# PSUM accumulators of the MoE expert loop: one fixed pair each for the up and down projections, with the conditional ones zeroed in advance

A Trainium2 kernel in Tile, reviewed for correctness before it was run.

## The reference

~~~python
import jax, jax.numpy as jnp
from jax import lax
import numpy as np
D_MODEL = 1024
BATCH = 1
SEQ = 512
DEPTH = 1
MEM_LEN = 256
HG_HEADS = 4
HG_KEY_DIM = 128
HG_VAL_DIM = 128
HG_CHUNK = 64
HG_QK = HG_HEADS * HG_KEY_DIM
HG_V = HG_HEADS * HG_VAL_DIM
SB_HEADS = 8
SB_HEAD_DIM = 64
SB_W = SB_HEADS * SB_HEAD_DIM
SB_BLOCK = 128
XA_HEADS = 4
XA_HEAD_DIM = D_MODEL // XA_HEADS
XA_W = XA_HEADS * XA_HEAD_DIM
N_GROUPS = 4
EXPERTS_PER_GROUP = 4
N_EXPERTS = N_GROUPS * EXPERTS_PER_GROUP
TOP_K_INNER = 2
EXPERT_FF = 512
IN_SPLITS = (HG_QK, HG_QK, HG_V, HG_V, SB_W, SB_W, SB_W, D_MODEL, D_MODEL)
N_IN = HG_QK * 2 + HG_V * 2 + SB_W * 3 + D_MODEL * 2
LN_EPS = 1e-5
RMS_EPS = 1e-6
DN_ALPHA = (2 * DEPTH) ** 0.25
DN_BETA = (8 * DEPTH) ** -0.25
kernel_name = "hybrid_hgrn2_stickbreaking_hmoe_deepnorm"
def layer_norm(x, g, b):
    xf = x.astype(jnp.float32)
    mu = jnp.mean(xf, axis=-1, keepdims=True)
    xc = xf - mu
    var = jnp.mean(xc * xc, axis=-1, keepdims=True)
    y = xc * lax.rsqrt(var + LN_EPS) * g.astype(jnp.float32) + b.astype(jnp.float32)
    return y.astype(x.dtype)
def hgrn2_branch(q, f_logit, i, g, lb, norm_g):
    B, S, _ = q.shape
    nc = S // HG_CHUNK
    f32 = jnp.float32
    def heads(t, d):
        t = t.astype(f32).reshape(B, nc, HG_CHUNK, HG_HEADS, d)
        return t.transpose(1, 0, 3, 2, 4)
    lbf = lb.astype(f32)
    forget = lbf + (1.0 - lbf) * jax.nn.sigmoid(f_logit.astype(f32))
    log_f = heads(jnp.log(forget), HG_KEY_DIM)
    kh = heads(1.0 - forget, HG_KEY_DIM)
    qh = heads(q, HG_KEY_DIM)
    vh = heads(i, HG_VAL_DIM)
    causal = jnp.tril(jnp.ones((HG_CHUNK, HG_CHUNK), dtype=bool))
    def step(state, xs):
        qc, kc, vc, lfc = xs
        b = jnp.cumsum(lfc, axis=-2)
        rel = b[:, :, :, None, :] - b[:, :, None, :, :]
        decay = jnp.exp(jnp.where(causal[:, :, None], rel, -jnp.inf))
        scores = jnp.einsum('bhtd,bhsd,bhtsd->bhts', qc, kc, decay)
        out = (jnp.einsum('bhts,bhsv->bhtv', scores, vc)
               + jnp.einsum('bhtd,bhdv->bhtv', qc * jnp.exp(b), state))
        b_last = b[:, :, -1:, :]
        new_state = (jnp.exp(b_last[:, :, 0, :, None]) * state
                     + jnp.einsum('bhsd,bhsv->bhdv', kc * jnp.exp(b_last - b), vc))
        return new_state, out
    s0 = jnp.zeros((B, HG_HEADS, HG_KEY_DIM, HG_VAL_DIM), f32)
    _, o = lax.scan(step, s0, (qh, kh, vh, log_f))
    o = o.transpose(1, 0, 3, 2, 4).reshape(B, S, HG_HEADS, HG_VAL_DIM)
    o = o * lax.rsqrt(jnp.mean(o * o, axis=-1, keepdims=True) + RMS_EPS) * norm_g.astype(f32)
    gate = jax.nn.silu(g.astype(f32)).reshape(B, S, HG_HEADS, HG_VAL_DIM)
    return (o * gate).reshape(B, S, HG_V).astype(q.dtype)
def stick_breaking_branch(q, k, v):
    B, S, _ = q.shape
    def heads(t):
        return t.reshape(B, S, SB_HEADS, SB_HEAD_DIM).transpose(0, 2, 1, 3)
    qh, kh, vh = heads(q), heads(k), heads(v)
    scale = SB_HEAD_DIM ** -0.5
    outs = []
    for blk in range(S // SB_BLOCK):
        t0 = blk * SB_BLOCK
        t1 = t0 + SB_BLOCK
        z = jnp.einsum('bhtd,bhsd->bhts', qh[:, :, t0:t1], kh[:, :, :t1]).astype(jnp.float32) * scale
        before = jnp.arange(t1)[None, :] < (t0 + jnp.arange(SB_BLOCK))[:, None]
        log_keep = jnp.where(before, jax.nn.log_sigmoid(-z), 0.0)
        shifted = jnp.pad(log_keep[..., 1:], ((0, 0), (0, 0), (0, 0), (0, 1)))
        tail = lax.cumsum(shifted, axis=3, reverse=True)
        weights = jnp.where(before, jnp.exp(jax.nn.log_sigmoid(z) + tail), 0.0)
        outs.append(jnp.einsum('bhts,bhsd->bhtd', weights.astype(vh.dtype), vh[:, :, :t1]))
    o = jnp.concatenate(outs, axis=2)
    return o.transpose(0, 2, 1, 3).reshape(B, S, SB_W)
def memory_cross_attention(h, mem, wq, wk, wv, wo):
    B, S, _ = h.shape
    M = mem.shape[1]
    q = (h @ wq).reshape(B, S, XA_HEADS, XA_HEAD_DIM)
    k = (mem @ wk).reshape(B, M, XA_HEADS, XA_HEAD_DIM)
    v = (mem @ wv).reshape(B, M, XA_HEADS, XA_HEAD_DIM)
    s = jnp.einsum('bshd,bmhd->bhsm', q, k).astype(jnp.float32) * (XA_HEAD_DIM ** -0.5)
    p = jax.nn.softmax(s, axis=-1).astype(v.dtype)
    o = jnp.einsum('bhsm,bmhd->bshd', p, v).reshape(B, S, XA_W)
    return o @ wo
def hierarchical_moe(h, wg, bg, we, be, w1, w3, w2):
    B, S, D = h.shape
    T = B * S
    hf = h.reshape(T, D)
    g_prob = jax.nn.softmax((hf @ wg).astype(jnp.float32) + bg.astype(jnp.float32), axis=-1)
    g_top, g_idx = lax.top_k(g_prob, 1)
    e_logits = ((hf @ we).astype(jnp.float32) + be.astype(jnp.float32)).reshape(T, N_GROUPS, EXPERTS_PER_GROUP)
    sel_idx = jnp.broadcast_to(g_idx[:, :, None], (T, 1, EXPERTS_PER_GROUP))
    in_group = jnp.take_along_axis(e_logits, sel_idx, axis=1)[:, 0]
    e_prob = jax.nn.softmax(in_group, axis=-1)
    e_top, e_idx = lax.top_k(e_prob, TOP_K_INNER)
    gate_w = g_top * (e_top / jnp.sum(e_top, axis=-1, keepdims=True))
    expert_ids = g_idx * EXPERTS_PER_GROUP + e_idx
    combine = jnp.einsum('tk,tke->te', gate_w,
                         jax.nn.one_hot(expert_ids, N_EXPERTS, dtype=jnp.float32)).astype(hf.dtype)
    y = jnp.zeros_like(hf)
    for e in range(N_EXPERTS):
        hidden = jax.nn.silu(hf @ w1[e]) * (hf @ w3[e])
        y = y + combine[:, e:e + 1] * (hidden @ w2[e])
    return y.reshape(B, S, D)
def setup_inputs(seed: int = 0) -> dict:
    key = jax.random.key(seed)
    ks = jax.random.split(key, 32)
    f32 = jnp.float32
    def nrm(k, shape, scale):
        return jax.random.normal(k, shape, f32) * scale
    def gain(k, shape):
        return jnp.ones(shape, f32) + 0.02 * jax.random.normal(k, shape, f32)
    return {
        "x": nrm(ks[0], (BATCH, SEQ, D_MODEL), 1.0),
        "mem": nrm(ks[1], (BATCH, MEM_LEN, D_MODEL), 1.0),
        "ln_in_g": gain(ks[2], (D_MODEL,)),
        "ln_in_b": nrm(ks[3], (D_MODEL,), 0.02),
        "w_in": nrm(ks[4], (DEPTH, D_MODEL, N_IN), D_MODEL ** -0.5),
        "hg_lb_logits": nrm(ks[5], (DEPTH + 1, HG_QK), 0.1),
        "hg_norm_g": gain(ks[6], (DEPTH, HG_VAL_DIM)),
        "w_branch_a": nrm(ks[7], (DEPTH, HG_V, D_MODEL), HG_V ** -0.5 * DN_BETA),
        "w_branch_b": nrm(ks[8], (DEPTH, SB_W, D_MODEL), SB_W ** -0.5 * DN_BETA),
        "w_mix_out": nrm(ks[9], (DEPTH, D_MODEL, D_MODEL), D_MODEL ** -0.5 * DN_BETA),
        "ln1_g": gain(ks[10], (DEPTH, D_MODEL)),
        "ln1_b": nrm(ks[11], (DEPTH, D_MODEL), 0.02),
        "xa_wq": nrm(ks[12], (DEPTH, D_MODEL, XA_W), D_MODEL ** -0.5),
        "xa_wk": nrm(ks[13], (DEPTH, D_MODEL, XA_W), D_MODEL ** -0.5),
        "xa_wv": nrm(ks[14], (DEPTH, D_MODEL, XA_W), D_MODEL ** -0.5 * DN_BETA),
        "xa_wo": nrm(ks[15], (DEPTH, XA_W, D_MODEL), XA_W ** -0.5 * DN_BETA),
        "ln2_g": gain(ks[16], (DEPTH, D_MODEL)),
        "ln2_b": nrm(ks[17], (DEPTH, D_MODEL), 0.02),
        "router_wg": nrm(ks[18], (DEPTH, D_MODEL, N_GROUPS), D_MODEL ** -0.5),
        "router_bg": nrm(ks[19], (DEPTH, N_GROUPS), 0.01),
        "router_we": nrm(ks[20], (DEPTH, D_MODEL, N_EXPERTS), D_MODEL ** -0.5),
        "router_be": nrm(ks[21], (DEPTH, N_EXPERTS), 0.01),
        "moe_w1": nrm(ks[22], (DEPTH, N_EXPERTS, D_MODEL, EXPERT_FF), D_MODEL ** -0.5),
        "moe_w3": nrm(ks[23], (DEPTH, N_EXPERTS, D_MODEL, EXPERT_FF), D_MODEL ** -0.5),
        "moe_w2": nrm(ks[24], (DEPTH, N_EXPERTS, EXPERT_FF, D_MODEL), EXPERT_FF ** -0.5 * DN_BETA),
        "ln3_g": gain(ks[25], (DEPTH, D_MODEL)),
        "ln3_b": nrm(ks[26], (DEPTH, D_MODEL), 0.02),
    }
def reference(x, mem, ln_in_g, ln_in_b, w_in, hg_lb_logits, hg_norm_g, w_branch_a, w_branch_b,
              w_mix_out, ln1_g, ln1_b, xa_wq, xa_wk, xa_wv, xa_wo, ln2_g, ln2_b,
              router_wg, router_bg, router_we, router_be, moe_w1, moe_w3, moe_w2, ln3_g, ln3_b):
    lower_bounds = jnp.cumsum(jax.nn.softmax(hg_lb_logits.astype(jnp.float32), axis=0), axis=0)
    split_at = list(np.cumsum(IN_SPLITS)[:-1])
    h = layer_norm(x, ln_in_g, ln_in_b)
    for l in range(DEPTH):
        proj = h @ w_in[l]
        q_hg, f_hg, i_hg, g_hg, q_sb, k_sb, v_sb, gate_a, gate_b = jnp.split(proj, split_at, axis=-1)
        y_a = hgrn2_branch(q_hg, f_hg, i_hg, g_hg, lower_bounds[l], hg_norm_g[l]) @ w_branch_a[l]
        y_b = stick_breaking_branch(q_sb, k_sb, v_sb) @ w_branch_b[l]
        merged = jax.nn.sigmoid(gate_a) * y_a + jax.nn.sigmoid(gate_b) * y_b
        h = layer_norm(DN_ALPHA * h + merged @ w_mix_out[l], ln1_g[l], ln1_b[l])
        h = layer_norm(DN_ALPHA * h + memory_cross_attention(h, mem, xa_wq[l], xa_wk[l], xa_wv[l], xa_wo[l]),
                       ln2_g[l], ln2_b[l])
        moe_out = hierarchical_moe(h, router_wg[l], router_bg[l], router_we[l], router_be[l],
                                   moe_w1[l], moe_w3[l], moe_w2[l])
        h = layer_norm(DN_ALPHA * h + moe_out, ln3_g[l], ln3_b[l])
    return h
_drawn_inputs = setup_inputs
def setup_inputs(seed=0):
    import zlib
    import numpy as np
    out = dict(_drawn_inputs(seed))
    spreads = {}
    factors = {'hg_lb_logits': 4.735,
     'hg_norm_g': 27.669,
     'router_bg': 22.019,
     'router_be': 34.094,
     'ln3_g': 21.811,
     'ln3_b': 21.869}
    for name, (base, spread) in spreads.items():
        noise = np.random.default_rng([zlib.crc32(name.encode()), seed]).standard_normal(out[name].shape)
        drawn = base * np.exp(spread * noise) if base else spread * noise
        out[name] = __import__('jax').numpy.asarray(drawn.astype(out[name].dtype))
    for name, factor in factors.items():
        out[name] = (out[name] * factor).astype(out[name].dtype)
    return out
~~~

## The kernel before

This version read memory that it had not written, or went out of bounds:

~~~text
RuntimeError: Attempt to read data for psum tensor I-5385_acc_5386 (id: 252) accessed memory that's potentially conflicting with
  - I-5141_acc_5142 (line 113, id: 240)
~~~

Parts that the change does not touch are left out, as marked.

~~~python
from contextlib import ExitStack
import concourse.bass as bass
import concourse.tile as tile
from concourse import mybir
from concourse._compat import with_exitstack
F32 = mybir.dt.float32
F32R = mybir.dt.float32r
BF = mybir.dt.bfloat16
I8 = mybir.dt.int8
I32 = mybir.dt.int32
AF = mybir.ActivationFunctionType
ALU = mybir.AluOpType
AX = mybir.AxisListType
P = 128
T = 512
NT = 4
D = 1024
ALPHA = 2.0 ** 0.25
WARM = 14
class Weights:
    def __init__(self, nc, ahead):
        self.nc, self.ahead = nc, ahead
# ... lines 23 to 40 left out
    def load(self):
        while self.raw_free and self.loaded < len(self.src):
            ap, buf = self.src[self.loaded], self.raw_free.pop(0)
            self.nc.sync.dma_start(buf.rearrange("p (k n) -> p k n", n=ap.shape[-1]), ap)
            self.raw[self.loaded] = buf
            self.loaded += 1
    def prepare(self, upto):
        while self.split <= min(upto, self.limit, len(self.src) - 1):
            j = self.split
            if not self.out_free:
                return
            hi, lo = self.own[j] = self.out_free.pop(0)
            raw = self.raw.pop(j)
            self.nc.scalar.copy(hi, raw)
            eng = self.nc.gpsimd if j in self.other else self.nc.vector
# ... lines 56 to 66 left out
    def done(self, j):
        if j in self.plain:
            self.raw_free.append(self.raw.pop(j))
            self.load()
            return
        del self.parts[j]
        out = self.own.pop(j)
        if out is not self.kept:
            self.out_free.append(out)
# ... lines 76 to 79 left out
def tile_kernel(ctx, tc, x, mem, ln_in_g, ln_in_b, w_in, hg_lb_logits, hg_norm_g, w_branch_a, w_branch_b,
# ... lines 81 to 84 left out
    pp = ctx.enter_context(tc.tile_pool(name="pp", bufs=1))
    ps = ctx.enter_context(tc.tile_pool(name="ps", bufs=4, space=bass.MemoryType.PSUM))
# ... lines 87 to 89 left out
    W = Weights(nc, 2)
# ... lines 91 to 111 left out
    def acc():
        return ps.tile([P, 512], F32, tag="acc", name=nc.get_next_instruction_name() + "_acc")
    def msp():
        return ps.tile([P, 512], F32, tag="ms", name=nc.get_next_instruction_name() + "_ms")
    def slot(i, shape, dt=F32, name=None):
        return pp.tile(shape, dt, tag=f"slot{i}", name=name)
    def work(name, shape, dt=F32, bufs=2):
        return pp.tile(shape, dt, tag=name, bufs=bufs, name=nc.get_next_instruction_name() + name)
    xres = pp.tile([P, NT, D], F32, tag="xres", name="xres")
# ... lines 121 to 123 left out
    gb_in = pp.tile([P, 2, D], F32, tag="gb", name="gb_in")
    for i, v in enumerate((ln_in_g, ln_in_b)):
        nc.sync.dma_start(gb_in[:, i], row_bcast(v, D))
    def load_gb(g, b):
        t = pp.tile([P, 2, D], F32, tag="gb", name=nc.get_next_instruction_name() + "gb")
# ... lines 129 to 131 left out
    raws = pp.tile([P, 4, 1024], F32, name="raws")
    def out_tile(i):
        t = pp.tile([P, 2, 1024], F32R, tag=f"out{i}", name=nc.get_next_instruction_name() + "_out")
# ... lines 135 to 141 left out
    ident = pp.tile([P, P], F32, name="ident")
# ... lines 143 to 145 left out
    mhalf = pp.tile([P, 16], F32, name="mhalf")
# ... lines 147 to 201 left out
    def natural(qs, xh, xl, evac, tiles=range(NT), before=None):
        accs = [acc() for t in tiles]
        for qi, j in enumerate(qs):
            if before:
# ... lines 206 to 213 left out
    def natural_major(qss, xh, xl, evac, before=None):
        for t in range(NT):
            if before:
                before(t)
            for c, qs in enumerate(qss):
                a = acc()
                for qi, j in enumerate(qs):
                    piece(a, qi, len(qs), W.get(j), lambda k: xh(k, t), lambda k: xl(k, t))
# ... lines 222 to 226 left out
    def trans(qs, xh, xl, evac, n=T):
        accs = [acc() for m in range(4)]
        for qi, j in enumerate(qs):
            wh, wl = W.get(j)
# ... lines 231 to 239 left out
    def trans_major(qs, xh, xl, evac):
        ws = [W.get(j) for j in qs]
        for m in range(4):
            a = acc()
            for qi, (wh, wl) in enumerate(ws):
                for kk in range(2):
# ... lines 246 to 258 left out
    V = slot(4, [P, NT, 512], name="hgV")
# ... lines 260 to 266 left out
    def meet(t, qs, parts):
        first = t not in V_acc
        if first:
            V_acc[t] = [acc(), 24]
        for q in qs:
            for x, w in parts:
# ... lines 273 to 279 left out
    HH, LH, HL = (0, 0), (1, 0), (0, 1)
# ... lines 281 to 311 left out
    lbl = pp.tile([P, 2, 4], F32, name="lbl")
    for r in range(2):
        nc.gpsimd.dma_start(lbl[:, r], hg_lb_logits[r].rearrange("(h p) -> p h", p=P))
    hgc = pp.tile([P, 3 * P], F32, name="hgc")
# ... lines 316 to 335 left out
    lb = pp.tile([P, 8], F32, name="lb")
    lbm = pp.tile([P, 4], F32, name="lbm")
# ... lines 338 to 344 left out
    FF = slot(5, [P, 4, T], name="hgF")
    K = slot(7, [P, 4, T], name="hgK")
    Q = slot(8, [P, 4, T], name="hgQ")
    ST = slot(9, [P, 4, 4, P], name="hgST")
# ... lines 349 to 363 left out
    G = slot(10, [P, NT, 512], name="hgG")
    wx = pp.tile([P, 2, T], F32, name="wx")
    sbk = pp.tile([P, 2, T + 1], F32, name="sbk")
    oTa_h = oTa_l = None
    def hgrn():
# ... lines 369 to 439 left out
        tc_ = pp.tile([P, 16], F32, name="tchunk")
# ... lines 441 to 444 left out
        S = None
        for c in range(4):
# ... lines 447 to 460 left out
            if c < 3:
# ... lines 462 to 473 left out
                S = S2
# ... lines 475 to 489 left out
    QS = pp.tile([P, 2, 4, T], F32R, tag="xres", name="sbQ")
    VS = slot(13, [P, NT, 512], name="sbV")
# ... lines 492 to 510 left out
    KS = [slot(11, [P, 4, T], F32R, name="sbK0"), pp.tile([P, 4, T], F32R, tag="out3", name="sbK1")]
# ... lines 512 to 520 left out
    Y = [pp.tile([P, 4, T], F32, tag="gb", name="ya0"), None]
# ... lines 522 to 526 left out
    def stick():
# ... lines 528 to 578 left out
        for i in range(len(items) + 2):
# ... lines 580 to 587 left out
            for e in range(2):
                if 1 <= i <= len(items):
                    turn(e, items[i - 1][1], wts.pop((i - 1, e)))
                    yield 1.2
    begin(stick())
# ... lines 593 to 602 left out
    xres = pp.tile([P, NT, D], F32, tag="xres", name="xres1")
# ... lines 604 to 613 left out
    def split_merged():
        while merged:
            h, l, g = merged.pop()
            for (hi, x), (lo, _) in zip(turned(h, g), turned(l, g)):
                split(hi, lo, x)
# ... lines 619 to 648 left out
    KX = [slot(i, [P, 2, 4, 256], F32R, name=f"KX{i}") for i in (5, 6)]
    VX = [slot(i, [P, 2, 2, 512], F32R, name=f"VX{i}") for i in (13, 8)]
# ... lines 651 to 676 left out
    PT = {}
# ... lines 678 to 698 left out
    def turn(h, tp):
        if tp == 0:
            xt[h] = [msp(), msp()]
        x = ex.pop((h, tp))
        for u in range(2):
            t = 2 * tp + u
# ... lines 705 to 749 left out
    rw = pp.tile([P, 8, 20], F32, name="rw")
    nc.gpsimd.dma_start(rw[:, :, 0:4], router_wg[0].rearrange("(k p) n -> p k n", p=P))
    nc.gpsimd.dma_start(rw[:, :, 4:20], router_we[0].rearrange("(k p) n -> p k n", p=P))
    rbias = pp.tile([P, 20], F32, name="rbias")
    nc.gpsimd.dma_start(rbias[:, 0:4], row_bcast(router_bg, 4))
    nc.gpsimd.dma_start(rbias[:, 4:20], row_bcast(router_be, 16))
    gb_p = pp.tile([P, 2, 8], F32, name="gb_p")
# ... lines 757 to 768 left out
    st2 = pp.tile([P, NT, 2, 6], F32, name="st2")
# ... lines 770 to 772 left out
    wgb = pp.tile([P, 8, 2, 20], F32, name="wgb")
    rcon = pp.tile([P, 2, 20], F32, name="rcon")
    wsum = []
    def route_consts():
        ones = wsum.pop()
        p = msp()
        nc.tensor.matmul(p[:, 0:40], ones[:, 0:P], ones[:, P:], start=True, stop=True)
# ... lines 780 to 825 left out
    NE = 16
# ... lines 827 to 831 left out
    C = take([5, 2, NT, NE], BF)
# ... lines 833 to 867 left out
    def route_logits(t):
        mv = mvs[t]
        L = logits[:, t].rearrange("p j k -> p (j k)")
# ... lines 871 to 874 left out
    def route_choose(ts):
        L, R = logits[:, ts], rank[:, ts]
        n = L.shape[1]
        A = work("w2k", [P, n, 5, 4, 4], bufs=5)
# ... lines 879 to 921 left out
    def gather0(t, q):
        if t == 1:
            xg0.append(acc())
        for k in range(4):
            nc.tensor.matmul(xg0[q][:, k * P:(k + 1) * P], by_chunk(xres[:, t])[:, 4 * q + k], oh0[t],
# ... lines 927 to 991 left out
            ts = slice(t // 2 * 2, t + 1)
            route_choose(ts)
        yield 2
        if t > 0:
            route_place(ts)
        route_base(t)
        if t == 1:
            yield 1
            route_told(ts)
    def ev_wo(c, t, a):
        residual(1)(t, a)
        mvs[t] = ln_stats(xres[:, t], st2[:, t])
        if t < NT - 1:
            ring([t])
        if t < NT - 1:
            begin(route_second(t), 2)
    iota16 = take([NE], where=1)
    nc.gpsimd.iota(iota16, pattern=[[1, NE]], base=0, channel_multiplier=0, allow_small_or_imprecise_dtypes=True)
    blk = wgb.rearrange("p k a n -> p (k a n)")[:, 0:4 * NE * 3].rearrange("p (a e b) -> p a e b", a=4, e=NE)
    nth = take([8], where=1)
    nc.gpsimd.iota(nth, pattern=[[1, 8]], base=1, channel_multiplier=0, allow_small_or_imprecise_dtypes=True)
    listed = take([2, 8], where=1)
    more = take([10], I32, where=1)
    natural_major([q_wo[1]], oc(0), oc(1), ev_wo, before=lambda t: begin(route_first(t), 2))
    for i in range(4):
        r = pp.tile([P, 2, D], F32, tag=f"out{i}", name=f"ringout{i}")
        W.buffers([r[:, 0], r[:, 1]])
    gather0(1, 0)
    finish()
    t = NT - 1
    route_in(t, 1)
    gather0(1, 1)
    route_scores(t, 1)
    gather0(0, 0)
    gather0(0, 1)
    route_fold(t)
    W.buffers([xres[:, 0]])
    gather0(2, 0)
    gather0(2, 1)
    normalise(xres[:, t], mvs[t], gb2)
    nc.scalar.dma_start(x2d[t * P:(t + 1) * P], xres[:, t])
    route_logits(t)
    route_choose(slice(t, t + 1))
    route_place(slice(t, t + 1))
    gather0(3, 0)
    gather0(3, 1)
    xgT = slot(3, [P, 2, 8, P], name="xgT")
    for q in range(2):
        (nc.scalar.copy, nc.vector.tensor_copy)[q](xgT[:, 0, 4 * q:4 * q + 4],
                                                   xg0[q].rearrange("p (k n) -> p k n", n=P))
    W.buffers([xres[:, 1]])
    ev, bv, fl, cum = (blk[:, i] for i in range(4))
    nc.gpsimd.iota(ev, pattern=[[1, NE], [0, 3]], base=0, channel_multiplier=0, allow_small_or_imprecise_dtypes=True)
    nc.gpsimd.iota(bv, pattern=[[0, NE], [P, 3]], base=P, channel_multiplier=0, allow_small_or_imprecise_dtypes=True)
    f1, c1 = fl.rearrange("p a b -> p (a b)"), cum.rearrange("p a b -> p (a b)")
    def count_tokens():
        p = counts[0] = msp()
        for t in range(NT):
            nc.tensor.matmul(p[:, 0:NE], ones_b, Mb[:, t], start=t == 0, stop=t == NT - 1)
        nc.vector.tensor_copy(tally, p[:, 0:NE])
    counts = [None]
    def count_blocks():
        nc.vector.tensor_tensor(fl, counts[0][:, 0:NE, None].to_broadcast([P, NE, 3]), bv, op=ALU.is_gt)
        nc.vector.tensor_reduce(cum[:, 0, 0:1], f1, op=ALU.add, axis=AX.X)
        nc.vector.tensor_copy(more[:, 8:9], cum[:, 0, 0:1])
    def list_blocks():
        nc.vector.tensor_tensor_scan(c1, f1, f1, 0.0, ALU.add, ALU.bypass)
        w, hit = (scratch[0][:, i * 512:i * 512 + 384].rearrange("p (a b) -> p a b", a=8) for i in range(2))
        nc.vector.tensor_tensor(hit, c1[:, None, :].to_broadcast([P, 8, 48]),
                                nth[:, :, None].to_broadcast([P, 8, 48]), op=ALU.is_equal)
        nc.vector.tensor_tensor(hit, hit, f1[:, None, :].to_broadcast([P, 8, 48]), op=ALU.mult)
        for i, v in enumerate((ev, bv)):
            nc.vector.tensor_tensor(w, hit, v.rearrange("p a b -> p (a b)")[:, None, :].to_broadcast([P, 8, 48]),
                                    op=ALU.mult)
            nc.vector.tensor_reduce(listed[:, i], w, op=ALU.add, axis=AX.X)
    def more_blocks():
        n = nc.values_load(more[0:1, 8:9], min_val=0, max_val=7)
        with tc.If(n > 0):
            list_blocks()
            with tc.For_i(0, n):
                one_block()
    def scatter(y, idx):
        nc.gpsimd.indirect_dma_start(out=yd[:, :], out_offset=bass.IndirectOffsetOnAxis(ap=idx, axis=0),
                                     in_=y, in_offset=None, bounds_check=T - 1,
                                     oob_is_err=False, compute_op=ALU.add)
    def one_block():
        nc.vector.tensor_copy(more[:, 0:1], listed[:, 0, 0:1])
        e = nc.sync.value_load(more[0:1, 0:1], min_val=0, max_val=NE - 1)
        eq = pp.tile([P, NE], F32, name="ob_eq", tag="rtL", bufs=2)
        nc.vector.tensor_scalar(eq, iota16, listed[:, 0, 0:1], None, op0=ALU.is_equal)
        xo, xoT, *g2 = scratch
        t3 = xo[:, 0:3 * NT * 2 * NE].rearrange("p (k t r e) -> p k t r e", k=3, t=NT, r=2)
        po = work("ob64", [P, 64], bufs=1)
        nc.vector.tensor_tensor(t3[:, 0].rearrange("p t r e -> p r t e"), pm,
                                eq[:, None, None, :].to_broadcast([P, 2, NT, NE]), op=ALU.mult)
        nc.vector.tensor_reduce(po[:, 0:4], t3[:, 0], op=ALU.add, axis=AX.XY)
        nc.vector.tensor_scalar(po[:, 0:4], po[:, 0:4], listed[:, 1, 0:1], None, op0=ALU.subtract)
        cb = work("oh2", [P, NT, 5], BF, bufs=1)
        for i, n in ((0, 2), (2, 3)):
            for k in range(n):
                nc.vector.tensor_tensor(t3[:, k].rearrange("p t r e -> p r t e"), C[:, i + k],
                                        eq[:, None, None, :].to_broadcast([P, 2, NT, NE]), op=ALU.mult)
            for k in range(n):
                nc.vector.tensor_reduce(po[:, 16:20], t3[:, k], op=ALU.add, axis=AX.XY)
                nc.vector.tensor_copy(cb[:, :, i + k], po[:, 16:20])
        oh = xoT[:, 0:NT * P // 2].bitcast(BF).rearrange("p (t n) -> p t n", t=NT)
        for t in range(NT):
            nc.vector.tensor_scalar(oh[:, t], slots_b, po[:, t:t + 1], None, op0=ALU.is_equal)
        p = msp()
        for t in range(NT):
            nc.tensor.matmul(p[:, 0:5], oh[:, t], cb[:, t], start=t == 0, stop=t == NT - 1)
        ix = work("obx", [P, 1], I32, bufs=1)
        nc.vector.tensor_reduce(po[:, 8:9], p[:, 0:2], op=ALU.add, axis=AX.X)
        nc.vector.tensor_scalar(ix[:, 0:1], po[:, 8:9], 4096.0, None, op0=ALU.add)
        nc.vector.tensor_reduce(po[:, 4:5], p[:, 2:5], op=ALU.add, axis=AX.X)
        nc.gpsimd.memset(xo, 0.0)
        nc.gpsimd.indirect_dma_start(out=xo, out_offset=None, in_=x2d[:, :],
                                     in_offset=bass.IndirectOffsetOnAxis(ap=ix[:, 0:1], axis=0),
                                     bounds_check=T - 1, oob_is_err=False)
        for q in range(2):
            p = acc()
            for i in range(4):
                nc.tensor.transpose(p[:, i * P:(i + 1) * P], xo[:, (4 * q + i) * P:(4 * q + i + 1) * P], ident)
            nc.scalar.copy(xoT[:, q * 512:(q + 1) * 512], p)
        n = 0
        def fetch(src):
            nonlocal n
            w = g2[n % 2]
            n += 1
            nc.sync.dma_start(w.rearrange("p (k n) -> p k n", n=src.shape[-1]), src)
            return w
        def dyn(w, r0, r1):
            return w[0, bass.ds(e, 1), r0:r1].rearrange("e (k p) n -> p (e k) n", p=P)
        hs = []
        for w in (moe_w1, moe_w3):
            a = acc()
            for q in range(4):
                b = fetch(dyn(w, 2 * q * P, (2 * q + 2) * P))
                for kk in range(2):
                    k = 2 * q + kk
                    nc.tensor.matmul(a, xoT[:, k * P:(k + 1) * P], b[:, kk * 512:(kk + 1) * 512], start=k == 0,
                                     stop=k == 7)
            hs.append(a)
        h, ht = xo[:, 0:T], xo[:, T:]
        nc.scalar.activation(h, hs[0], AF.Silu)
        nc.vector.tensor_tensor(h, h, hs[1], op=ALU.mult)
        p = msp()
        for i in range(4):
            nc.tensor.transpose(p[:, i * P:(i + 1) * P], h[:, i * P:(i + 1) * P], ident)
        nc.scalar.copy(ht, p)
        a = [acc(), acc()]
        for k in range(4):
            b = fetch(dyn(moe_w2, k * P, (k + 1) * P))
            for j in range(2):
                nc.tensor.matmul(a[j], ht[:, k * P:(k + 1) * P], b[:, j * 512:(j + 1) * 512], start=k == 0, stop=k == 3)
        for j in range(2):
            nc.scalar.activation(xoT[:, j * 512:(j + 1) * 512], a[j], AF.Copy, scale=po[:, 4:5])
        scatter(xoT, ix[:, 0:1])
        nx = work("ob64", [P, 64], bufs=1)
        nc.vector.tensor_copy(nx[:, 0:14].rearrange("p (a b) -> p a b", a=2), listed[:, :, 1:8])
        nc.vector.tensor_copy(listed[:, :, 0:7], nx[:, 0:14].rearrange("p (a b) -> p a b", a=2))
    told = msp()
    route_base(t)
    route_told(slice(2, 4))
    one_hots()
    def tell():
        count_tokens()
        sums(told[:, 0:NE], [(r, t, k) for r, t in all_rt for k in range(2)])
        nc.vector.tensor_scalar(gidx, told[:, 0:NE], 4096.0, None, op0=ALU.add)
        gather(1)
        yield 1
        W.buffers([xres[:, 2], xres[:, 3]])
        count_blocks()
        nc.vector.tensor_copy(tok, told[:, 0:NE])
        yield 0.5
        yield from route_gates()
    def tell_gates():
        yield 0.5
        yield from route_gates_rest()
        yield 2
        sums(told[:, NE:2 * NE], [(r, t, k) for r, t in all_rt for k in range(2, 5)])
        nc.vector.tensor_copy(gate, told[:, NE:2 * NE])
        yield 1
        for i, (s0, n) in enumerate(((0, 64), (64, 32), (96, 32))):
            for k in range(0, P, n):
                nc.tensor.matmul(told[k:k + n, (i + 2) * NE:(i + 3) * NE], ident[:, s0:s0 + n], gate, start=True, stop=True)
        nc.vector.tensor_copy(gates_at, told[:, 2 * NE:5 * NE].rearrange("p (a e) -> p a e", e=NE))
    gbr = pp.tile([P, 2, D], F32, tag="gb", name="ringgb")
    ys = [gbr[:, 0], wx.rearrange("p a n -> p (a n)")]
    scratch = []
    def turn_in(e):
        xg = by_chunk(gbr[:, 1])
        for q in range(2):
            p = msp()
            for i in range(4):
                nc.tensor.transpose(p[:, i * P:(i + 1) * P], xg[:, 4 * q + i], ident)
            (nc.scalar.copy, nc.vector.tensor_copy)[q](xgT[:, e % 2, 4 * q:4 * q + 4],
                                                       p.rearrange("p (k n) -> p k n", n=P))
    begin(tell(), 2)
    hT, beyond = {}, {}
    def further(e, part):
        n = beyond[e]
        with tc.If(n > 64):
            part(0)
            with tc.If(n > 96):
                part(1)
    def up(e):
        x, a, b = xgT[:, e % 2], acc(), acc()
        ws = []
        for q, js in enumerate(q_up[e]):
            ws.append([W.get(j) for j in js])
            for k in range(2):
                c = 2 * q + k
                for i, w in enumerate(reversed(ws[q])):
                    nc.tensor.matmul(a[64 * i:64 * i + 64], x[:, c, 0:64], w[:, k * 512:(k + 1) * 512], start=c == 0,
                                     stop=c == 7)
            tick()
        if e == 0:
            finish()
        beyond[e] = nc.tensor.value_load(tally[0:1, e:e + 1], min_val=0, max_val=T)
        def part(g):
            for c in range(8):
                for i in range(4):
                    o = c % 2 * 512 + i % 2 * 256
                    nc.tensor.matmul(b[32 * i:32 * i + 32, 256 * g:256 * g + 256],
                                     x[:, c, 64 + 32 * g:96 + 32 * g], ws[c // 2][i // 2][:, o:o + 256],
                                     start=c == 0, stop=c == 7)
        further(e, part)
        for js in q_up[e]:
            for j in js:
                W.done(j)
        h = work("w2k", [P, T], bufs=5)
        for s, gated, other in ((slice(0, 64), a[64:128], a[0:64]), (slice(64, 128), b[0:64], b[64:128])):
            nc.scalar.activation(h[s], gated, AF.Silu)
            nc.vector.tensor_tensor(h[s], h[s], other, op=ALU.mult)
        return h
    def turn_hidden(e, h, p=None):
        p = p or msp()
        for i in range(4):
            nc.tensor.transpose(p[:, i * P:(i + 1) * P], h[:, i * P:(i + 1) * P], ident)
        x = work("w2k", [P, T], bufs=5)
        nc.vector.tensor_copy(x, p)
        hT[e] = x.rearrange("p (k n) -> p k n", n=P)
    def down(e):
        x, a, b = hT.pop(e), acc(), acc()
        ws = [W.get(j) for j in q_w2[e]]
        for k, w in enumerate(ws):
            for n in range(2):
                nc.tensor.matmul(a[64 * n:64 * n + 64], x[:, k, 0:64], w[:, n * 512:(n + 1) * 512], start=k == 0,
                                 stop=k == 3)
            tick()
        def part(g):
            for k, w in enumerate(ws):
                s = slice(64 + 32 * (k // 2), 96 + 32 * (k // 2))
                for i in range(4):
                    nc.tensor.matmul(b[32 * i:32 * i + 32, 256 * g:256 * g + 256], x[:, 2 * g + k % 2, s],
                                     w[:, 256 * i:256 * i + 256], start=k == 0, stop=k == 3)
        further(e, part)
        for j in q_w2[e]:
            W.done(j)
        finish()
        y = ys[e % 2]
        for n in range(2):
            s = slice(64 * n, 64 * n + 64)
            nc.scalar.activation(y[0:64, n * 512:(n + 1) * 512], a[s], AF.Copy, scale=gates_at[s, 0, e:e + 1])
        for i in range(4):
            s, c = slice(32 * i, 32 * i + 32), slice(256 * i, 256 * i + 256)
            nc.scalar.activation(y[64:96, c], b[s, 0:256], AF.Copy, scale=gates_at[s, 1, e:e + 1])
            nc.vector.tensor_scalar(y[96:128, c], b[s, 256:512], gates_at[s, 2, e:e + 1], None, op0=ALU.mult)
        return y
    for e in range(NE - 1):
        h = up(e)
        turn_in(e + 1)
        if e + 2 < NE:
            gather(e + 2)
        if e == 13:
            scratch.extend(W.raw_free.pop() for i in range(4))
            more_blocks()
            W.buffers(scratch)
        if e == 0:
            begin(tell_gates())
        if e > 0:
            scatter(down(e - 1), gidx[:, e - 1:e])
        turn_hidden(e, h)
    own, os, yh, yl, zs, gs, free = {}, {}, {}, {}, {}, {}, []
    def owners(iota_t, e):
        own[e] = work("w2k", [P, T], F32R, bufs=5)
        nc.vector.tensor_scalar(own[e], iota_t, tok[:, e:e + 1], None, op0=ALU.is_equal)
    def last_loads():
        assert W.loaded == len(W.src)
        r = next(i for i in rings if all(any(b is f for f in W.raw_free) for b in rings[i]))
        free.extend(b for b in W.raw_free if not any(b is h for h in rings[r]))
        iota_t = free.pop()[:, 0:T]
        nc.gpsimd.iota(iota_t, pattern=[[1, T]], base=-4096, channel_multiplier=0,
                       allow_small_or_imprecise_dtypes=True)
        for e in (NE - 2, NE - 1):
            owners(iota_t, e)
        for i, v in enumerate((ln3_g, ln3_b)):
            gs[i] = free.pop()
            nc.gpsimd.dma_start(gs[i], row_bcast(v, D))
        return r
    def load_tiles(ts):
        for t in ts:
            zs[t] = free.pop()
            nc.gpsimd.dma_start(zs[t], yd[t * P:(t + 1) * P])
    def parts(e, y, room):
        b = slot(room, [P, 2, 2, T], F32R, name=f"yg{e}")
        yh[e], yl[e] = b[:, 0], b[:, 1]
        for n in range(2):
            split(yh[e][:, n], yl[e][:, n], y[:, n * T:(n + 1) * T])
    def combine(e, t, o, start, stop):
        for n in range(2):
            nc.tensor.matmul(o[n], own[e][:, t * P:(t + 1) * P], yh[e][:, n], start=start, stop=False)
            nc.tensor.matmul(o[n], own[e][:, t * P:(t + 1) * P], yl[e][:, n], start=False, stop=stop)
    def begin_tile(t):
        os[t] = [acc(), acc()] if t % 2 else [msp(), msp()]
        combine(NE - 2, t, os[t], True, False)
    h = up(NE - 1)
    r = last_loads()
    load_tiles(range(NT))
    parts(NE - 2, down(NE - 2), r)
    turn_hidden(NE - 1, h)
    begin_tile(0)
    begin_tile(1)
    parts(NE - 1, down(NE - 1), 3)
    st = pp.tile([P, NT, 8], F32, name="st3")
    sq = free.pop(0)
    ys = [free.pop(0) for t in range(NT)]
    halves = [slice(n * T, (n + 1) * T) for n in range(2)]
    def from_memory(t):
        for n in range(2):
            nc.tensor.matmul(os[t][n], ident, zs[t][:, halves[n]], start=False, stop=False)
    def sums_vector(t):
        bn = work("bnst", [P, 2, 6])
        for n in range(2):
            nc.vector.bn_stats(bn[:, n], os[t][n])
        nc.vector.bn_aggr(st[:, t, 2:4], bn.rearrange("p a b -> p (a b)"))
        nc.gpsimd.tensor_scalar(st[:, t, 4:5], st[:, t, 3:4], 1e-5, None, op0=ALU.add)
        rsqrt(st[:, t, 5:6], st[:, t, 4:5])
    def totals(t):
        for n in range(2):
            zn = zs[t][:, halves[n]]
            if t == 2:
                nc.scalar.activation(zn, os[t][n], AF.Copy, accum_out=st[:, t, n:n + 1])
            else:
                nc.vector.scalar_tensor_tensor(zn, os[t][n], 1.0, zn, op0=ALU.mult, op1=ALU.add,
                                               accum_out=st[:, t, n:n + 1])
    def mean(t):
        s = st[:, t]
        nc.vector.tensor_scalar(s[:, 2:3], s[:, 0:1], s[:, 1:2], -1.0 / D, op0=ALU.add, op1=ALU.mult)
    def deviation(t):
        s = st[:, t]
        nc.scalar.activation(sq, zs[t], AF.Square, bias=s[:, 2:3], accum_out=s[:, 3:4])
        nc.gpsimd.tensor_scalar(s[:, 4:5], s[:, 3:4], 1.0 / D, 1e-5, op0=ALU.mult, op1=ALU.add)
        rsqrt(s[:, 5:6], s[:, 4:5])
    def centred(t):
        op = ALU.subtract if t == 0 else ALU.add
        if t:
            nc.vector.scalar_tensor_tensor(ys[t], zs[t], st[:, t, 2:3], gs[0], op0=op, op1=ALU.mult)
        else:
            for n in range(2):
                nc.vector.scalar_tensor_tensor(ys[t][:, halves[n]], os[t][n], st[:, t, 2:3], gs[0][:, halves[n]],
                                               op0=op, op1=ALU.mult)
    def scaled(t, h):
        nc.scalar.mul(ys[t][:, h], ys[t][:, h], st[:, t, 5:6])
        nc.gpsimd.tensor_tensor(ys[t][:, h], ys[t][:, h], gs[1][:, h], op=ALU.add)
        nc.sync.dma_start(out[t * P:(t + 1) * P, h], ys[t][:, h])
    def shifted(t, parts):
        for h in parts:
            nc.vector.scalar_tensor_tensor(ys[t][:, h], ys[t][:, h], st[:, t, 5:6], gs[1][:, h], op0=ALU.mult,
                                           op1=ALU.add)
            nc.sync.dma_start(out[t * P:(t + 1) * P, h], ys[t][:, h])
    from_memory(0)
    combine(NE - 1, 0, os[0], False, True)
    combine(NE - 1, 1, os[1], False, True)
    begin_tile(2)
    from_memory(2)
    combine(NE - 1, 2, os[2], False, True)
    sums_vector(0)
    centred(0)
    scaled(0, slice(0, D))
    totals(2)
    totals(1)
    begin_tile(3)
    combine(NE - 1, 3, os[3], False, True)
    mean(1)
    deviation(1)
    centred(1)
    mean(2)
    deviation(2)
    centred(2)
    totals(3)
    mean(3)
    scaled(1, halves[0])
    shifted(1, [halves[1]])
    deviation(3)
    shifted(2, [slice(0, D)])
    centred(3)
    shifted(3, halves)
_INS = ['x', 'mem', 'ln_in_g', 'ln_in_b', 'w_in', 'hg_lb_logits', 'hg_norm_g', 'w_branch_a', 'w_branch_b',
        'w_mix_out', 'ln1_g', 'ln1_b', 'xa_wq', 'xa_wk', 'xa_wv', 'xa_wo', 'ln2_g', 'ln2_b', 'router_wg',
        'router_bg', 'router_we', 'router_be', 'moe_w1', 'moe_w3', 'moe_w2', 'ln3_g', 'ln3_b']
_OUTS = [((1, 512, 1024), 'float32')]
def kernel(**inputs):
    import numpy as _np
    import concourse.bacc as _bacc
    import concourse.tile as _tile
    from concourse import mybir as _mybir
    from concourse.bass_utils import run_bass_kernel_spmd as _run
    nc = _bacc.Bacc("TRN2", target_bir_lowering=False, num_devices=1)
    arrays, args = {}, []
    for name in _INS:
        a = _np.ascontiguousarray(inputs[name])
        arrays[f"in_{name}_dram"] = a
        args.append(nc.dram_tensor(f"in_{name}_dram", a.shape, _mybir.dt.from_np(a.dtype), kind="ExternalInput").ap())
    for i, (shape, dtype) in enumerate(_OUTS):
        dt = _mybir.dt.from_np(_np.dtype(dtype))
        args.append(nc.dram_tensor(f"out_{i}_dram", shape, dt, kind="ExternalOutput").ap())
    with _tile.TileContext(nc) as tc:
        tile_kernel(tc, *args)
    r = _run(nc, [arrays], core_ids=[0])
    got = tuple(r.results[0][f"out_{i}_dram"] for i in range(len(_OUTS)))
    return got[0]
~~~

## The change

The expert loop multiplies 64 token slots always and two further groups of 32 only when an expert has that many tokens, so the second accumulator of `up` and of `down` may go unwritten in a trip and yet be read. The change allocates both accumulator pairs once, before the loop, and clears the two conditional ones with a vector memset. Every expert then reuses the same banks, so a read of a skipped group finds zeros or an earlier expert's finite sums. Those rows are neutralised by their gate and by the out-of-range scatter index.

~~~diff
--- before.py
+++ after.py
@@ -1188,16 +1188,19 @@
             (nc.scalar.copy, nc.vector.tensor_copy)[q](xgT[:, e % 2, 4 * q:4 * q + 4],
                                                        p.rearrange("p (k n) -> p k n", n=P))
     begin(tell(), 2)
     hT, beyond = {}, {}
+    sums_up, sums_down = [acc(), acc()], [acc(), acc()]
+    for z in (sums_up[1], sums_down[1]):
+        nc.vector.memset(z, 0.0)
     def further(e, part):
         n = beyond[e]
         with tc.If(n > 64):
             part(0)
             with tc.If(n > 96):
                 part(1)
     def up(e):
-        x, a, b = xgT[:, e % 2], acc(), acc()
+        x, (a, b) = xgT[:, e % 2], sums_up
         ws = []
         for q, js in enumerate(q_up[e]):
             ws.append([W.get(j) for j in js])
             for k in range(2):
@@ -1232,9 +1235,9 @@
         x = work("w2k", [P, T], bufs=5)
         nc.vector.tensor_copy(x, p)
         hT[e] = x.rearrange("p (k n) -> p k n", n=P)
     def down(e):
-        x, a, b = hT.pop(e), acc(), acc()
+        x, (a, b) = hT.pop(e), sums_down
         ws = [W.get(j) for j in q_w2[e]]
         for k, w in enumerate(ws):
             for n in range(2):
                 nc.tensor.matmul(a[64 * n:64 * n + 64], x[:, k, 0:64], w[:, n * 512:(n + 1) * 512], start=k == 0,
~~~

## The check

The check is the build for the chip, then a run in the instruction-level simulator with its race detector on. The run must end, and the outputs must be finite and agree with the reference within bounds. The ways it can end:

A. it passes
B. a data race: two accesses to the same memory (SBUF, PSUM or DRAM) that nothing orders, a PSUM bank conflict among them
C. a semaphore race: a wait that different increments can meet, or an increment or clear that is not ordered with a wait and can change what the wait sees
D. deadlock or hang: instructions wait on each other for ever, whether the build finds the cycle, the simulator stops, or the run times out
E. NaN or inf turns up in an output or on the way
F. wrong values: finite, but they differ from the reference by more than the check allows
G. a read of memory that was never written or still holds another tile's data, or an access out of bounds
H. the build refuses the kernel: no space, an operand or instruction that the hardware rules do not allow, or a check of the builder such as low-precision accumulation
I. the chip stops the program with an error

## The review, before the run

**The earlier fault.** `b` was a fresh `acc()` in each trip, written only inside `further(e, part)` and read unconditionally, for example by `nc.scalar.activation(h[s], gated, AF.Silu)` with `gated` equal to `b[0:64]`. With the branches skipped, the read met bytes that still belonged to another tile. Now `sums_up[1]` and `sums_down[1]` are written by `nc.vector.memset(z, 0.0)` over the whole bank and stay the same tiles for all 16 experts. That read is closed.

**PSUM banks.** The pool `ps` has `bufs=4` and two tags, `acc` and `ms`, so it fills all 8 banks, four per tag. `sums_up` and `sums_down` are four `acc` tiles. The two memsets take two slots, the first matmul of `up(0)` takes the third, and that of `down(0)` takes the fourth.

A tile gives its slot back only after its last accessor. For `sums_up` that is the read in `up(NE - 1)`; for `sums_down` it is the read in `down(NE - 1)`. From `down(0)` until `up(15)` no `acc` slot is free.

**Other users of `acc` in that span.**
- `gather0` takes two for `xg0`. They are read into `xgT` before the loop, so they are released in time.
- `turn_in`, `turn_hidden`, `told` and `count_tokens` use `msp()` and are not affected.
- `begin_tile(1)` takes two after `up(15)`. `sums_up` is finished by then, so this fits.
- `begin_tile(3)` takes two after `down(15)`. This fits as well.
- `one_block` does not fit. At `e == 13` the loop calls `more_blocks()`, which traces `one_block()` under `tc.If(n > 0)` and `tc.For_i(0, n)`. Its body calls `p = acc()` twice, then `a = acc()` for each of `moe_w1` and `moe_w3` with both kept in `hs`, then `a = [acc(), acc()]`.

The body is traced whatever `n` is at run time. Its first transpose into `p` needs a fifth `acc` slot while four are held.

The held slots come free only after work written later: `up(14)` and `up(15)` for one pair, `down(12)` to `down(15)` for the other. That work cannot run inside the `If`, which is scheduled as one unit. It cannot easily move ahead of it either.

So the block waits for a release behind itself. In the old code each `up` and `down` released its pair in the same trip, so `one_block` found slots.

**Accumulation flags.** `a` is written in two 64-partition halves, each opened by `start=c == 0` or `start=k == 0`. `b` is written per 32-partition quadrant. `part(1)` clears the bits of a quadrant whose `part(0)` columns are already complete, and by the Trainium skill's PSUM page such a start clears bits and not data. This is safe.

**Stale columns of `b`.** A skipped group keeps zeros or finite sums of an earlier expert. The rows appear to be scaled by a zero gate and to carry an index past `T - 1`, which `bounds_check=T - 1, oob_is_err=False` drops. No NaN path is visible.

**Order across trips.** `up(e + 1)` overwrites `sums_up` after the Silu and multiply of `up(e)` have read it. This is a write after read on one tile, which Tile orders. It costs overlap but not correctness.

**Operand rules.** The memset is a float32 VectorE write to PSUM, which is allowed. Shapes and slices are unchanged.

**Least trust.** The `acc()` calls in `one_block`, reached at `e == 13` with all four `acc` slots held by tiles that are used again afterwards. The slot cycle should be found while the kernel is built.

Chances: A 8%, B 2%, C 1%, D 79%, E 1%, F 2%, G 3%, H 4%, I 0%.

Forecast: D

## The result

The version deadlocked.

~~~text
DeadlockException: Deadlock detected!
Tile I-8092_acc_8093 (needed by I-8019, BassTileConditionalBlock from kernel.py::1069) is waiting for a slot of tag 'acc' of pool 'ps' (bufs=4); all of that tag's slots are held by I-5383_acc_5384, I-5385_acc_5386, I-5387_acc_5388, I-5389_acc_5390.
If the tiles on a line above must be live at the same time, raise bufs= for their tag or give some of them another tag.
  line 1413, in kernel: with _tile.TileContext(nc) as tc:
~~~

## The repair

A later version passed the same check. Against the failing version:

~~~diff
--- before.py
+++ after.py
@@ -1103,49 +1103,48 @@
         ix = work("obx", [P, 1], I32, bufs=1)
         nc.vector.tensor_reduce(po[:, 8:9], p[:, 0:2], op=ALU.add, axis=AX.X)
         nc.vector.tensor_scalar(ix[:, 0:1], po[:, 8:9], 4096.0, None, op0=ALU.add)
         nc.vector.tensor_reduce(po[:, 4:5], p[:, 2:5], op=ALU.add, axis=AX.X)
         nc.gpsimd.memset(xo, 0.0)
         nc.gpsimd.indirect_dma_start(out=xo, out_offset=None, in_=x2d[:, :],
                                      in_offset=bass.IndirectOffsetOnAxis(ap=ix[:, 0:1], axis=0),
                                      bounds_check=T - 1, oob_is_err=False)
         for q in range(2):
-            p = acc()
+            p = sums_up[q]
             for i in range(4):
                 nc.tensor.transpose(p[:, i * P:(i + 1) * P], xo[:, (4 * q + i) * P:(4 * q + i + 1) * P], ident)
             nc.scalar.copy(xoT[:, q * 512:(q + 1) * 512], p)
         n = 0
         def fetch(src):
             nonlocal n
             w = g2[n % 2]
             n += 1
             nc.sync.dma_start(w.rearrange("p (k n) -> p k n", n=src.shape[-1]), src)
             return w
         def dyn(w, r0, r1):
             return w[0, bass.ds(e, 1), r0:r1].rearrange("e (k p) n -> p (e k) n", p=P)
         hs = []
-        for w in (moe_w1, moe_w3):
-            a = acc()
+        for w, a in zip((moe_w1, moe_w3), sums_down):
             for q in range(4):
                 b = fetch(dyn(w, 2 * q * P, (2 * q + 2) * P))
                 for kk in range(2):
                     k = 2 * q + kk
                     nc.tensor.matmul(a, xoT[:, k * P:(k + 1) * P], b[:, kk * 512:(kk + 1) * 512], start=k == 0,
                                      stop=k == 7)
             hs.append(a)
         h, ht = xo[:, 0:T], xo[:, T:]
         nc.scalar.activation(h, hs[0], AF.Silu)
         nc.vector.tensor_tensor(h, h, hs[1], op=ALU.mult)
         p = msp()
         for i in range(4):
             nc.tensor.transpose(p[:, i * P:(i + 1) * P], h[:, i * P:(i + 1) * P], ident)
         nc.scalar.copy(ht, p)
-        a = [acc(), acc()]
+        a = sums_up
         for k in range(4):
             b = fetch(dyn(moe_w2, k * P, (k + 1) * P))
             for j in range(2):
                 nc.tensor.matmul(a[j], ht[:, k * P:(k + 1) * P], b[:, j * 512:(j + 1) * 512], start=k == 0, stop=k == 3)
         for j in range(2):
             nc.scalar.activation(xoT[:, j * 512:(j + 1) * 512], a[j], AF.Copy, scale=po[:, 4:5])
         scatter(xoT, ix[:, 0:1])
         nx = work("ob64", [P, 64], bufs=1)
         nc.vector.tensor_copy(nx[:, 0:14].rearrange("p (a b) -> p a b", a=2), listed[:, :, 1:8])
~~~

## Which parts matter

Each of these was run through the same check:

- only the part of the repair at lines 1112 to 1112 (from `p = acc()`) of the failing version: deadlocked, as before
- only the part of the repair at lines 1126 to 1127 (from `for w in (moe_w1, moe_w3):`) of the failing version: deadlocked, as before
- only the part of the repair at lines 1142 to 1142 (from `a = [acc(), acc()]`) of the failing version: deadlocked, as before
- the repair without its part at lines 1112 to 1112 (from `p = acc()`) of the failing version: deadlocked ("DeadlockException: Deadlock detected! / Tile I-8092_acc_8093 (needed by I-8094, InstMatmult from kernel.py::1114) is waiting for a slot of tag 'acc' of pool 'ps' (bufs=4); all of that tag's slots are held by I-5383_acc_5384, I-5385_acc_5386, I-5387_acc_5388, I-5389_acc_5390. / If the tiles on a line above must be live at the same time, raise bufs= for their tag or give some of them another tag.")
- the repair without its part at lines 1126 to 1127 (from `for w in (moe_w1, moe_w3):`) of the failing version: deadlocked, as before
- the repair without its part at lines 1142 to 1142 (from `a = [acc(), acc()]`) of the failing version: deadlocked ("DeadlockException: Deadlock detected! / Tile I-8156ob64_8157 (needed by I-8158, InstTensorCopy from kernel.py::1150) is waiting for a slot of tag 'ob64' of pool 'pp' (bufs=1); all of that tag's slots are held by I-8051ob64_8052. / Tile I-8135_acc_8136 (needed by I-8140, InstMatmult from kernel.py::1145) is waiting for a slot of tag 'acc' of pool 'ps' (bufs=4); all of that tag's slots are held by I-5383_acc_5384, I-5385_acc_5386, I-5387_acc_5388, I-5389_acc_5390.")

## Why

**The lines.** The change allocates `sums_up, sums_down = [acc(), acc()], [acc(), acc()]` before the expert loop. Tag `acc` of pool `ps` has `bufs=4`, so these four tiles are all the slots of that tag. The four holders in the message, `I-5383_acc_5384` to `I-5389_acc_5390`, have consecutive names. That fits the four consecutive `acc()` calls.

**Holders in code order.** The tiles are created first and used by `up` and `down` of every expert. A slot returns only after the tile's last access. For `sums_up` that access is in `up(NE - 1)`, and for `sums_down` it is in `down(NE - 1)`. Both stand after the `for e in range(NE - 1)` loop.

**Waiter in code order.** In the trip `e == 13`, `more_blocks()` comes after `up(13)` and before `scatter(down(e - 1), ...)`, which calls `down(12)`. It traces `one_block()` inside `with tc.If(n > 0):`, which counts out to line 1069, the conditional block in the message. The body is traced whatever `n` is at run time.

Its first `p = acc()` needs a fifth slot. The run that left out only that part of the repair confirms this. It reports the same tile `I-8092_acc_8093`, now needed by the instruction at line 1114, the transpose into `p`.

So the block waits for slots of tiles that are accessed again after it, in `up(14)`, `up(15)` and `down(12)` to `down(15)`. In the older code each `up` and `down` took its own pair, and the slots could return between trips.

**The repair.** `one_block` stops asking for slots and writes the four tiles already held:
- The transposes of the gathered rows `xo` use `p = sums_up[q]`.
- The two up-projections use `sums_down`.
- The last product uses `a = sums_up`.

The part runs show that all three places are needed. Each one alone still deadlocks, and the repair without any one of them still deadlocks. With all four slots held past the block, any one of the three places left as it was is enough.

In the run without the last part, the message also lists an `ob64` wait. That follows from the `acc` wait. `nx` needs the single `ob64` slot held by `po`, and `po` is last read by `scale=po[:, 4:5]`, after the products that have no `acc` slot.

This is a cure and not a silencing. At the call, no result in the four tiles is still wanted; a group skipped later may then read what the block left there, as it may read an earlier expert's sums. The result of `up(13)` has already been read into `h`, and that of `down(11)` was read in the trip before. Inside the block, each tile is read out before it is written again: `sums_up` is copied into `xoT` before the last product reuses it, and `sums_down` is read into `h`.

The two memsets have no part in the demand for a fifth slot. The repair keeps them, and they still answer the earlier read of another tile's data.

**What is not settled.** No run shows which edge stops `up(14)` and the later calls from being scheduled ahead of the block. The kernel's own `tc.manual_schedule()` is a candidate in the code. Nor is it shown whether `n > 0` occurred in the passing run, so the values computed by the repaired `one_block` may be untested. A higher `bufs` for `acc` was not run; with two tags of four one-bank tiles the eight PSUM banks are already full.

## On a chip

No harm on a chip is shown, because the build stops with `DeadlockException` and there is no program to run. The wait is for a slot in the builder's allocation, not for a semaphore on hardware; this rests on the tool message.

## The review in hindsight

The forecast was right, and the review named both the place and the mechanism. The deciding step was to list every other user of the `acc` tag during the time the four tiles are held. That ended in "Its first transpose into `p` needs a fifth `acc` slot while four are held." The run without the first part of the repair points at exactly that transpose.

The review also kept the traced body apart from the run-time count with "The body is traced whatever `n` is at run time." This stops the conditional branch from being dismissed.

One link stayed weak. "It cannot easily move ahead of it either" gives a plausible reason and does not derive it as a binding order. The deadlock confirms the outcome but does not show the reason.

## What to carry to other kernels

When a tile taken afresh in each trip is hoisted out of a loop, its slot is held until its last access, which is in the last trip that uses it or after the loop. Count the tag's slots again and look for every other allocation of that tag in between, including those in helper functions and conditional blocks that may never run. If the hoisted tiles take all the slots, each such allocation can be given another tag, more `bufs` where there is room, or a held tile whose value is no longer wanted; in the last case, check what later reads of the tile will find. One that is left over can still deadlock the build, as the part runs did here.
